# A change to a kernel

A Trainium2 kernel in Tile. Each change is traced through the code before it is run; then its result is given, and at the end why.

## The inputs

From the reference program:

~~~python
D_MODEL = 2048
BATCH = 1
SEQ = 256
DEPTH = 2
MIX_WIDTH = D_MODEL
A_HEAD_DIM = 64
A_WIDTH = 3 * D_MODEL // 8
A_Q_HEADS = A_WIDTH // A_HEAD_DIM
A_KV_HEADS = A_Q_HEADS // 3
A_GROUP = A_Q_HEADS // A_KV_HEADS
A_KV_WIDTH = A_KV_HEADS * A_HEAD_DIM
WINDOW = 128
ATTN_BLOCK = 128
ROPE_THETA = 500000.0
ROT_DIM = A_HEAD_DIM // 4
B_WIDTH = D_MODEL // 4
B_CONV_WIDTH = 31
C_HEAD_DIM = 128
C_HEADS = (MIX_WIDTH - A_WIDTH - B_WIDTH) // C_HEAD_DIM
C_WIDTH = C_HEADS * C_HEAD_DIM
C_CONV_WIDTH = 4
CHUNK = 64
EPS = 1e-6
MAX_POS_OFFSET = 4096
COL_SPLITS = (A_WIDTH, A_KV_WIDTH, A_KV_WIDTH, A_WIDTH,
              2 * B_WIDTH, B_WIDTH,
              3 * C_WIDTH, C_HEADS, C_HEADS, C_WIDTH)
IN_COLS = sum(COL_SPLITS)
kernel_name = "hybrid_swa_conformer_gdn_parallel"
_drawn_inputs = setup_inputs
def setup_inputs(seed: int = 0) -> dict:
    key = jax.random.key(seed)
    ks = jax.random.split(key, 24)
    nrm = jax.random.normal
    x = nrm(ks[0], (BATCH, SEQ, D_MODEL), jnp.float32)
    offset = jax.random.randint(ks[1], (BATCH, 1), 0, MAX_POS_OFFSET, dtype=jnp.int32)
    positions = (offset + jnp.arange(SEQ, dtype=jnp.int32)[None, :]).astype(jnp.int32)
    norm_w = 1.0 + 0.02 * nrm(ks[2], (DEPTH, D_MODEL))
    w_in = nrm(ks[3], (DEPTH, D_MODEL, IN_COLS)) * D_MODEL ** -0.5
    q_norm_w = 1.0 + 0.02 * nrm(ks[4], (DEPTH, A_HEAD_DIM))
    k_norm_w = 1.0 + 0.02 * nrm(ks[5], (DEPTH, A_HEAD_DIM))
    sinks = nrm(ks[6], (DEPTH, A_Q_HEADS))
    b_conv_w = nrm(ks[7], (DEPTH, B_CONV_WIDTH, B_WIDTH)) * B_CONV_WIDTH ** -0.5
    b_conv_b = 0.02 * nrm(ks[8], (DEPTH, B_WIDTH))
    b_ln_w = 1.0 + 0.02 * nrm(ks[9], (DEPTH, B_WIDTH))
    b_ln_b = 0.02 * nrm(ks[10], (DEPTH, B_WIDTH))
    b_pw_w = nrm(ks[11], (DEPTH, B_WIDTH, B_WIDTH)) * B_WIDTH ** -0.5
    b_pw_b = 0.02 * nrm(ks[12], (DEPTH, B_WIDTH))
    c_conv_w = nrm(ks[13], (DEPTH, C_CONV_WIDTH, 3 * C_WIDTH)) * C_CONV_WIDTH ** -0.5
    c_a_log = jnp.log(jax.random.uniform(ks[14], (DEPTH, C_HEADS), minval=1.0, maxval=16.0))
    dt = jnp.exp(jax.random.uniform(ks[15], (DEPTH, C_HEADS),
                                    minval=math.log(1e-3), maxval=math.log(1e-1)))
    c_dt_bias = dt + jnp.log(-jnp.expm1(-dt))
    c_onorm_w = 1.0 + 0.02 * nrm(ks[16], (DEPTH, C_HEAD_DIM))
    w_out = nrm(ks[17], (DEPTH, MIX_WIDTH, D_MODEL)) * MIX_WIDTH ** -0.5
    return {"x": x, "positions": positions, "norm_w": norm_w, "w_in": w_in,
            "q_norm_w": q_norm_w, "k_norm_w": k_norm_w, "sinks": sinks,
            "b_conv_w": b_conv_w, "b_conv_b": b_conv_b, "b_ln_w": b_ln_w,
            "b_ln_b": b_ln_b, "b_pw_w": b_pw_w, "b_pw_b": b_pw_b,
            "c_conv_w": c_conv_w, "c_a_log": c_a_log, "c_dt_bias": c_dt_bias,
            "c_onorm_w": c_onorm_w, "w_out": w_out}
def setup_inputs(seed=0):
    import zlib
    import numpy as np
    out = dict(_drawn_inputs(seed))
    spreads = {}
    factors = {'norm_w': 3.141,
     'q_norm_w': 8.0,
     'k_norm_w': 8.0,
     'sinks': 15.795,
     'b_conv_b': 5.644,
     'b_ln_w': 8.0,
     'b_ln_b': 8.0,
     'b_pw_b': 7.192,
     'c_onorm_w': 5.515}
    for name, (base, spread) in spreads.items():
        noise = np.random.default_rng([zlib.crc32(name.encode()), seed]).standard_normal(out[name].shape)
        drawn = base * np.exp(spread * noise) if base else spread * noise
        out[name] = __import__('jax').numpy.asarray(drawn.astype(out[name].dtype))
    for name, factor in factors.items():
        out[name] = (out[name] * factor).astype(out[name].dtype)
    return out
~~~

## The kernel

This version passes the check below. Parts that the changes do not touch are left out, as marked.

~~~python
import math
from contextlib import ExitStack
import concourse.bass as bass
import concourse.tile as tile
from concourse import mybir
from concourse._compat import with_exitstack
F32 = mybir.dt.float32
F32R = mybir.dt.float32r
I32 = mybir.dt.int32
AF = mybir.ActivationFunctionType
ALU = mybir.AluOpType
AX = mybir.AxisListType
PSUM = bass.MemoryType.PSUM
DRAM = bass.MemoryType.DRAM
P = 128
T = 256
D = 2048
KT = D // P
DEPTH = 2
EPS = 1e-6
HA, HKV, DA = 12, 4, 64
HC, DC = 6, 128
BT = 4
KB = 31
KC = 4
QA0, KA0, VA0, ZA0 = 0, 768, 1024, 1280
UB0, ZB0 = 2048, 3072
QC0, KC0, VC0 = 3584, 4352, 5120
BA0, ZC0 = 5888, 5900
NEG = -1.0e30
MAGIC = 12582912.0
TWO_PI = 2.0 * math.pi
CW1 = 6.28125
CW2 = 0.0019350051879882812
CW3 = TWO_PI - CW1 - CW2
PI_LOW = 3.1415925
INV_FREQ = [500000.0 ** (-(2.0 * j) / 16.0) for j in range(8)]
class Background:
    def __init__(self):
        self.chain, self.fill = [], []
    def pump(self, budget):
        for tasks in (self.chain, self.fill):
            while budget > 0 and tasks:
                try:
                    budget -= next(tasks[0])
                except StopIteration:
                    tasks.pop(0)
    def drain(self):
        self.pump(1e30)
@with_exitstack
def hybrid_trunk(ctx: ExitStack, tc: tile.TileContext, x, positions, norm_w, w_in, q_norm_w,
                 k_norm_w, sinks, b_conv_w, b_conv_b, b_ln_w, b_ln_b, b_pw_w, b_pw_b, c_conv_w,
                 c_a_log, c_dt_bias, c_onorm_w, w_out, out, dbg=None):
    nc = tc.nc
    V, S, G, PE = nc.vector, nc.scalar, nc.gpsimd, nc.tensor
    const = ctx.enter_context(tc.tile_pool(name="const", bufs=1))
    wp = ctx.enter_context(tc.tile_pool(name="wp", bufs=4))
    xp = ctx.enter_context(tc.tile_pool(name="xp", bufs=1))
    mp = ctx.enter_context(tc.tile_pool(name="mp", bufs=1))
    cp = ctx.enter_context(tc.tile_pool(name="cp", bufs=2))
    dp = ctx.enter_context(tc.tile_pool(name="dp", bufs=1, space=DRAM))
    pacc = ctx.enter_context(tc.tile_pool(name="pacc", bufs=3, space=PSUM))
    pmx = ctx.enter_context(tc.tile_pool(name="pmx", bufs=5, space=PSUM))
    uid = [0]
    def nm(s):
        uid[0] += 1
        return f"{s}_{uid[0]}"
    def big(shape, s, dt=F32):
        return mp.tile(shape, dt, tag="big", bufs=NBIG, name=nm(s))
    def mid(shape, s, dt=F32):
        return mp.tile(shape, dt, tag="mid", bufs=NMID, name=nm(s))
    def sml(shape, s, dt=F32):
        return mp.tile(shape, dt, tag="sml", bufs=NSML, name=nm(s))
    def cmp_(shape, s, dt=F32):
        return cp.tile(shape, dt, tag=s, bufs=2, name=nm(s))
    def bank(shape, s):
        return pmx.tile(shape, F32, tag="mx", name=nm(s))
    NBIG, NMID, NSML = 11, 8, 6
    def show(name, ap):
        if dbg is not None and name in dbg:
            nc.sync.dma_start(dbg[name], ap)
    ident = const.tile([P, P], F32, name="ident")
    G.memset(ident, 0.0)
    G.affine_select(out=ident, in_=ident, pattern=[[-1, P]], compare_op=ALU.not_equal, fill=1.0,
                    base=0, channel_multiplier=1)
    ones = const.tile([P, P], F32, name="ones")
    G.memset(ones, 1.0)
    onesr = const.tile([P, P], F32R, name="onesr")
    V.tensor_copy(onesr, ones)
    ucum = const.tile([P, P], F32, name="ucum")
    G.affine_select(out=ucum, in_=ones, pattern=[[1, P]], compare_op=ALU.is_ge, fill=0.0, base=0,
                    channel_multiplier=-1)
    lstr = const.tile([P, P], F32R, name="lstr")
    tmpc = const.tile([P, P], F32, name="tmpc")
    G.affine_select(out=tmpc, in_=ones, pattern=[[-1, P]], compare_op=ALU.is_gt, fill=0.0, base=0,
                    channel_multiplier=1)
    V.tensor_copy(lstr, tmpc)
    mask16 = const.tile([P, 4, 2, 16], F32, name="mask16")
    G.memset(mask16, 0.0)
    G.memset(mask16[:, :, 1, :], 1.0)
    G.affine_select(out=mask16, in_=mask16, pattern=[[-32, 4], [0, 2], [0, 16]],
# ... lines 102 to 104 left out
    amask = const.tile([P, 2, P], F32, name="amask")
# ... lines 106 to 110 left out
    mean_b = const.tile([P, P], F32, name="mean_b")
    G.memset(mean_b, 1.0 / 512.0)
    expo = const.tile([P, 2, 64], F32, name="expo")
    G.memset(expo[:, 0, :], -0.5)
    G.memset(expo[:, 1, :], 0.5)
    def power(dst, src, half, n):
        e = expo[:, half, :n]
        if len(src.shape) == 3:
            e = e.rearrange("p (a b) -> p a b", a=src.shape[1])
        G.tensor_tensor(dst, src, e, ALU.pow)
    prow = const.tile([66, P], F32, name="prow")
    for r0, a, r in ((0, norm_w, 32), (32, b_conv_b, 8), (40, b_ln_w, 8), (48, b_ln_b, 8),
                     (56, b_pw_b, 8), (64, c_onorm_w, 2)):
        S.dma_start(prow[r0:r0 + r, :], a.rearrange("l (k p) -> (l k) p", p=P))
    brow = mid([DEPTH * KB, 512], "brow")
    S.dma_start(brow, b_conv_w.rearrange("l k c -> (l k) c"))
    crow = [big([DEPTH * KC, 9 * P], "crow") for _ in range(2)]
    for i in range(2):
        S.dma_start(crow[i], c_conv_w.rearrange("l k c -> (l k) c")[:, 9 * P * i:9 * P * (i + 1)])
    qkw = const.tile([P, 2, DEPTH, DA], F32, name="qkw")
    S.dma_start(qkw[:, 0], q_norm_w.partition_broadcast(P))
    S.dma_start(qkw[:, 1], k_norm_w.partition_broadcast(P))
    snk = const.tile([P, DEPTH, HA], F32, name="snk")
    S.dma_start(snk, sinks.partition_broadcast(P))
    alog = const.tile([P, DEPTH, HC], F32, name="alog")
    S.dma_start(alog, c_a_log.partition_broadcast(P))
    dtb = const.tile([P, DEPTH, HC], F32, name="dtb")
    S.dma_start(dtb, c_dt_bias.partition_broadcast(P))
    posi = const.tile([P, 2], I32, name="posi")
    S.dma_start(posi, positions.rearrange("o (t p) -> p (o t)", p=P), allow_slow_non_contiguous=True)
    prm = const.tile([P, 66], F32, name="prm")
    cbt = const.tile([P, BT, DEPTH * KB], F32, name="cbt")
    cct = const.tile([P, 18, DEPTH * KC], F32, name="cct")
    def small_params():
        pt = bank([P, 512], "pt")
        PE.transpose(pt[:, :66], prow[:66, :], ident[:66, :66])
        V.tensor_copy(prm, pt[:, :66])
        pt = bank([P, BT, DEPTH * KB], "pt")
        for i in range(BT):
            PE.transpose(pt[:, i, :], brow[:, i * P:(i + 1) * P], ident[:62, :62])
        V.tensor_copy(cbt, pt)
        pt = bank([P, 18, DEPTH * KC], "pt")
        for i in range(18):
            PE.transpose(pt[:, i, :], crow[i // 9][:, (i % 9) * P:(i % 9 + 1) * P], ident[:8, :8])
        V.tensor_copy(cct, pt)
        V.tensor_scalar(prm[:, 40:56], prm[:, 40:56], 0.5, None, ALU.mult)
        V.tensor_scalar(qkw[:, 0], qkw[:, 0], DA ** -0.5, None, ALU.mult)
        S.activation(alog, alog, AF.Exp)
    cs = const.tile([P, 2, 2, 8], F32, name="cs")
    def rope_tables():
# ... lines 161 to 166 left out
        V.tensor_tensor(ang, posf.unsqueeze(2).to_broadcast([P, 2, 8]),
                        invf.unsqueeze(1).to_broadcast([P, 2, 8]), ALU.mult)
        for which, shift in ((0, math.pi / 2), (1, 0.0)):
            n = cmp_([P, 2, 8], "rn")
            r = cmp_([P, 2, 8], "rr")
            V.tensor_scalar(n, ang, 1.0 / TWO_PI, shift / TWO_PI, ALU.mult, ALU.add)
            V.tensor_scalar(n, n, MAGIC, None, ALU.add)
            V.tensor_scalar(n, n, MAGIC, None, ALU.subtract)
            V.scalar_tensor_tensor(r, n, -CW1, ang, ALU.mult, ALU.add)
            V.scalar_tensor_tensor(r, n, -CW2, r, ALU.mult, ALU.add)
            V.scalar_tensor_tensor(r, n, -CW3, r, ALU.mult, ALU.add)
            if shift:
                V.tensor_scalar(r, r, shift, None, ALU.add)
            V.tensor_scalar(r, r, PI_LOW, -PI_LOW, ALU.min, ALU.max)
            S.activation(cs[:, which], r, AF.Sin)
    def stage(parts, n):
        st = wp.tile([P, 8 * 268], F32, tag="st", bufs=3, name=nm("st"))
        v = st[:, :8 * n].rearrange("p (k c) -> p k c", k=8)
        for c0, src in parts:
            nc.sync.dma_start(v[:, :, c0:c0 + src.shape[2]], src)
        return v
    def split(v):
        k, n = v.shape[1], v.shape[2]
        hi = wp.tile([P, 4 * 268], F32R, tag="wh", bufs=4, name=nm("wh"))
        lo = wp.tile([P, 4 * 268], F32R, tag="wl", bufs=4, name=nm("wl"))
        hi = hi[:, :k * n].rearrange("p (k c) -> p k c", k=k)
        lo = lo[:, :k * n].rearrange("p (k c) -> p k c", k=k)
        S.activation(hi, v, AF.Copy)
        V.tensor_tensor(lo, v, hi.bitcast(F32), ALU.subtract)
        return hi, lo
    bg = Background()
    BUD = {"ub": 1.2, "va": 1.3, "c": 0.5, "a": 1.2, "g": 1.2, "out": 1.3}
    ACT_TAPS = 3
    def mm3(acc, wh, wl, ah, al, first, last):
        PE.matmul(acc, wh, ah, start=first, stop=False, skip_group_check=True)
        PE.matmul(acc, wh, al, start=False, stop=False, skip_group_check=True)
        PE.matmul(acc, wl, ah, start=False, stop=last, skip_group_check=True)
    def granules(parts_of):
        for s in range(2):
            v, = [stage(*parts_of(s))]
            for g in range(2):
                yield 8 * s + 4 * g, split(v[:, 4 * g:4 * g + 4, :])
    def channel_block(src, col, act, kind):
        acc = pacc.tile([P, 2, T], F32, tag="acc", name=nm("acc"))
        w = src.rearrange("(k p) c -> p k c", p=P)
        for k0, (hi, lo) in granules(
                lambda s: ([(0, w[:, 8 * s:8 * s + 8, col:col + 256])], 256)):
            for c in range(2):
                cc = slice(c * P, (c + 1) * P)
                for k in range(4):
                    ah, al = act(k0 + k)
                    mm3(acc[:, c, :], hi[:, k, cc], lo[:, k, cc], ah, al,
                        k0 + k == 0 and c == 0, k0 + k == KT - 1)
            bg.pump(BUD[kind])
        return acc
    def token_block(src, cols, act, kind):
        n = sum(b for _, b in cols)
        accs = [pacc.tile([P, 512], F32, tag="acc", name=nm("acc")) for _ in range(2)]
        w = src.rearrange("(k p) c -> p k c", p=P)
        if n <= 268:
            def parts(s):
                r, c0 = [], 0
                for a, b in cols:
                    r.append((c0, w[:, 8 * s:8 * s + 8, a:a + b]))
                    c0 += b
                return r, n
            gr = granules(parts)
            step = 4
        else:
            col = cols[0][0]
            def gen():
                for s in range(4):
                    st = wp.tile([P, 8 * 268], F32, tag="st", bufs=3, name=nm("st"))
                    v = st[:, :2048].rearrange("p (k c) -> p k c", k=4)
                    nc.sync.dma_start(v, w[:, 4 * s:4 * s + 4, col:col + 512])
                    for g in range(2):
                        yield 4 * s + 2 * g, split(v[:, 2 * g:2 * g + 2, :])
            gr = gen()
            step = 2
        for k0, (hi, lo) in gr:
            for k in range(step):
                ah, al = act(k0 + k)
                for tb in range(2):
                    ts = slice(tb * P, (tb + 1) * P)
                    acc = accs[tb][:, :n]
                    f, e = k0 + k == 0, k0 + k == KT - 1
                    PE.matmul(acc, ah[:, ts], hi[:, k, :], start=f, stop=False)
                    PE.matmul(acc, ah[:, ts], lo[:, k, :], start=False, stop=False)
                    PE.matmul(acc, al[:, ts], hi[:, k, :], start=False, stop=e)
            bg.pump(BUD[kind])
        return accs
    xscr = dp.tile([KT // 2, P, 2 * T], F32, name="xscr")
    xh, xl, ssq = {}, {}, {}
    def set_x(l, i, xt):
        nc.sync.dma_start(xscr[i], xt.rearrange("p a t -> p (a t)"))
        for c in range(2):
            k = 2 * i + c
            nw = prm[:, l * KT + k:l * KT + k + 1]
            h = xp.tile([P, T], F32R, tag=f"xh{k}", name=nm("xh"))
            lo = xp.tile([P, T], F32R, tag=f"xl{k}", name=nm("xl"))
            S.activation(h, xt[:, c, :], AF.Copy, scale=nw)
            V.scalar_tensor_tensor(lo, xt[:, c, :], nw, h.bitcast(F32), ALU.mult, ALU.subtract)
            xh[k], xl[k] = h, lo
        sq = mid([P, 2, T], "sq")
        S.activation(sq, xt, AF.Square)
        if i == 0:
            acc = cp.tile([P, 2, T], F32, tag="ssq", bufs=1, name=nm("ssq"))
# ... lines 274 to 277 left out
    def row_of(col, f, name):
        dg = mid([P, 2, P], "dg")
        for tb in range(2):
            V.tensor_scalar(dg[:, tb, :], ident, col[:, tb:tb + 1], f, ALU.mult, ALU.mult)
        ps = bank([P, T], "rowp")
        PE.matmul(ps, ones, dg.rearrange("p a t -> p (a t)"), start=True, stop=True)
        r = cp.tile([P, T], F32, tag=name, bufs=1, name=nm(name)) if name == "hrow" else \
            mid([P, T], name)
        V.tensor_copy(r, ps)
        return r
    def norm_scale(l):
        ps = bank([P, 2], "ssp")
        for tb in range(2):
            for c in range(2):
                PE.matmul(ps[:, tb:tb + 1], ssq[l][:, c, tb * P:(tb + 1) * P], ones[:, 0:1],
                          start=(c == 0), stop=(c == 1))
        m = cmp_([P, 2], "msq")
        V.tensor_scalar(m, ps, 1.0 / D, EPS, ALU.mult, ALU.add)
        rstd = cmp_([P, 2], "rstd")
        power(rstd, m, 0, 2)
        return rstd, row_of(rstd, 0.5, "hrow")
    def bc2(row):
        return row.unsqueeze(1).to_broadcast([P, 2, T])
    def half_silu(dst, hx):
        th = mid([P, 2, T], "th")
        S.activation(th, hx, AF.Tanh)
        V.scalar_tensor_tensor(dst, th, 1.0, hx, ALU.add, ALU.mult)
    def layer(l):
        win, wout = w_in[l], w_out[l]
        act = lambda k: (xh[k], xl[k])
        scale = {}
        def get_scale():
            if not scale:
                scale["rstd"], scale["hrow"] = norm_scale(l)
            return scale["rstd"], scale["hrow"]
        def proj(col, kind):
            acc = channel_block(win, col, act, kind)
            _, hrow = get_scale()
            z = mid([P, 2, T], "z")
            V.tensor_tensor(z, acc, bc2(hrow), ALU.mult)
            return z
        res = {}
        bh = big([P, BT, T], "bh")
        halves = [proj(UB0 + 256 * i, "ub") for i in range(2)]
        for i in range(2):
            g = proj(UB0 + 512 + 256 * i, "ub")
            th = mid([P, 2, T], "th")
            S.activation(th, g, AF.Tanh)
            V.scalar_tensor_tensor(bh[:, 2 * i:2 * i + 2, :], th, 1.0, halves[i], ALU.add,
                                   ALU.mult)
        show(f"bh{l}", bh)
        bg.fill.append(mixer_b(l, bh, res))
        accs = token_block(win, [(VA0, 256), (BA0, 12)], act, "va")
        rstd, hrow = get_scale()
        va = mp.tile([P, 2, HKV, DA], F32, tag="va", bufs=1, name=nm("va"))
        ba = cmp_([P, 2, 2 * HC], "ba")
        for tb in range(2):
            S.activation(va[:, tb].rearrange("p h d -> p (h d)"), accs[tb][:, :256], AF.Copy,
                         scale=rstd[:, tb:tb + 1])
            S.activation(ba[:, tb, :], accs[tb][:, 256:268], AF.Copy, scale=rstd[:, tb:tb + 1])
        beta2, g = c_scalars(l, ba)
        show(f"g{l}", g)
        kT = big([P, HC, T], "ckT")
        ssk = cmp_([P, 2, HC], "ssk")
        ssqq = cmp_([P, 2, HC], "ssqq")
        def conv(ct, z, dst):
            ca = mid([P, 2, T], "ca")
            for c in range(2):
                w = cct[:, ct + c, l * KC:(l + 1) * KC]
                S.activation(ca[:, c, :], z[:, c, :], AF.Copy, scale=w[:, 3:4])
                for s in range(1, 4):
                    V.scalar_tensor_tensor(ca[:, c, s:], z[:, c, :T - s], w[:, 3 - s:4 - s],
                                           ca[:, c, s:], ALU.mult, ALU.add)
            half_silu(dst, ca)
        def sums(src, dst, h0):
            ps = bank([P, 2, 2, DC], "tsum")
            for c in range(2):
                for tb in range(2):
                    PE.transpose(ps[:, c, tb, :], src[:, h0 + c, tb * P:(tb + 1) * P], ident)
            for c in range(2):
                for tb in range(2):
                    junk = cmp_([P, DC], "junk")
                    S.activation(junk, ps[:, c, tb, :], AF.Square,
                                 accum_out=dst[:, tb, h0 + c:h0 + c + 1])
        qs = big([P, 2, HA, DA], "aqs")
        ks = mid([P, 2, HKV, DA], "aks")
        ssa = cmp_([P, 2, HA + HKV], "ssa")
        def qk_block(blk):
            accs = token_block(win, [(512 * blk, 512)], act, "a")
            for tb in range(2):
                r = rstd[:, tb:tb + 1]
                if blk == 0:
                    S.activation(qs[:, tb, 0:8, :].rearrange("p h d -> p (h d)"), accs[tb],
                                 AF.Copy, scale=r)
                else:
                    S.activation(qs[:, tb, 8:12, :].rearrange("p h d -> p (h d)"),
                                 accs[tb][:, :256], AF.Copy, scale=r)
                    S.activation(ks[:, tb].rearrange("p h d -> p (h d)"), accs[tb][:, 256:],
                                 AF.Copy, scale=r)
                sq = mid([P, 8, DA], "asq")
                S.activation(sq.rearrange("p h d -> p (h d)"), accs[tb], AF.Square, scale=r)
                V.tensor_reduce(ssa[:, tb, 8 * blk:8 * blk + 8], sq, AX.X, ALU.add)
        for i in range(3):
            z = proj(KC0 + 256 * i, "c")
            conv(6 + 2 * i, z, kT[:, 2 * i:2 * i + 2, :])
            sums(kT, ssk, 2 * i)
        sk = cmp_([P, 2, HC], "sk")
        V.tensor_scalar(sk, ssk, EPS, None, ALU.add)
        nk = cmp_([P, 2, HC], "nk")
        power(nk, sk, 1, 2 * HC)
        tj = cmp_([P, 2, HC], "tj")
        V.reciprocal(tj, sk)
        V.scalar_tensor_tensor(tj, tj, 0.5, beta2, ALU.mult, ALU.mult)
        qk_block(0)
        qT = big([P, HC, T], "cqT")
        for i in range(3):
            z = proj(QC0 + 256 * i, "c")
            conv(2 * i, z, qT[:, 2 * i:2 * i + 2, :])
            sums(qT, ssqq, 2 * i)
        qk_block(1)
        bg.chain.append(mixer_a(l, qs, ks, va, ssa, res))
        vr = big([P, 2, HC, DC], "cvr")
        for i in range(3):
            z = proj(VC0 + 256 * i, "c")
            vt = mid([P, 2, T], "vt")
            conv(12 + 2 * i, z, vt)
            ps = bank([P, 2, 2, DC], "vtp")
            for c in range(2):
                for tb in range(2):
                    PE.transpose(ps[:, c, tb, :], vt[:, c, tb * P:(tb + 1) * P], ident)
            V.tensor_tensor(
                vr[:, :, 2 * i:2 * i + 2, :].rearrange("p t h d -> p h t d"), ps,
                nk[:, :, 2 * i:2 * i + 2].rearrange("p t h -> p h t").unsqueeze(3)
                .to_broadcast([P, 2, 2, DC]), ALU.mult)
        show(f"kT{l}", kT)
        show(f"qT{l}", qT)
        show(f"vr{l}", vr)
        bg.chain.append(mixer_c(l, qT, kT, vr, tj, g, ssqq, res))
        y = {}
        for key, n, col, k0 in (("a", 6, ZA0, 0), ("b", 4, ZB0, 6), ("c", 6, ZC0, 10)):
            s = big([P, n, T], "s" + key)
            for i in range(n // 2):
                z = proj(col + 256 * i, "g")
                half_silu(s[:, 2 * i:2 * i + 2, :], z)
            bg.fill.append(gated(key, n, k0, s, res, y))
        bg.drain()
        for i in range(KT // 2):
            xt = xp.tile([P, 2, T], F32, tag="xt", bufs=3, name=nm("xt"))
            nc.scalar.dma_start(xt.rearrange("p a t -> p (a t)"), xscr[i])
            acc = channel_block(wout, 256 * i, lambda k: y[k], "out")
            V.tensor_tensor(xt, xt, acc, ALU.add)
            if l + 1 < DEPTH:
                set_x(l + 1, i, xt)
            else:
                ps = bank([P, 2, 2, P], "otp")
                for tb in range(2):
                    for c in range(2):
                        PE.transpose(ps[:, tb, c, :], xt[:, c, tb * P:(tb + 1) * P], ident)
                ot = mid([P, 2, 256], "ot")
                S.activation(ot, ps.rearrange("p t c q -> p t (c q)"), AF.Copy)
                nc.sync.dma_start(
                    out[0].rearrange("(t p) c -> p t c", p=P)[:, :, 256 * i:256 * i + 256], ot)
    def gated(key, n, k0, s, res, y):
        while key not in res:
            bg.chain and bg.pump(0.1)
        o = res.pop(key)
        yh = big([P, n, T], "yh", F32R)
        yl = big([P, n, T], "yl", F32R)
# ... lines 446 to 453 left out
    def mixer_b(l, h, res):
        acc = big([P, BT, T], "bacc")
# ... lines 456 to 474 left out
        show(f"bconv{l}", acc)
        s2 = mid([P, 2, T], "s2")
        V.tensor_tensor(s2, acc[:, 0:2, :], acc[:, 2:4, :], ALU.add)
        mu = bank([P, T], "mu")
# ... lines 479 to 490 left out
        m = cmp_([P, 2], "bvar")
        V.tensor_scalar(m, ps, EPS, None, ALU.add)
        r = cmp_([P, 2], "brs")
        power(r, m, 0, 2)
# ... lines 495 to 512 left out
        for half in range(2):
            st = wp.tile([P, 8 * 268], F32, tag="st", bufs=3, name=nm("st"))
            v = st[:, :1024].rearrange("p (k c) -> p k c", k=4)
            nc.sync.dma_start(v, w[:, :, 256 * half:256 * half + 256])
            wh, wl = split(v)
            ps = bank([P, 2, T], "pwp")
            for c in range(2):
                for k in range(4):
                    cc = slice(c * P, (c + 1) * P)
                    mm3(ps[:, c, :], wh[:, k, cc], wl[:, k, cc], sh[:, k, :], sl[:, k, :],
                        c == 0 and k == 0, k == 3)
            for c in range(2):
# ... lines 525 to 530 left out
    def c_scalars(l, ba):
        beta2 = cmp_([P, 2, HC], "beta2")
        S.activation(beta2, ba[:, :, 0:HC], AF.Tanh, scale=0.5)
        V.tensor_scalar(beta2, beta2, 1.0, None, ALU.add)
        xa = cmp_([P, 2, HC], "xa")
        V.tensor_tensor(xa, ba[:, :, HC:], dtb[:, l].unsqueeze(1).to_broadcast([P, 2, HC]),
# ... lines 537 to 541 left out
        yv = cmp_([P, 2, HC], "ya")
        V.tensor_scalar(yv, u, 1.0, None, ALU.add)
        ln = cmp_([P, 2, HC], "lna")
        S.activation(ln, yv, AF.Ln)
        e = cmp_([P, 2, HC], "ea")
        V.tensor_scalar(e, yv, 1.0, None, ALU.subtract)
        V.tensor_tensor(e, u, e, ALU.subtract)
        ry = cmp_([P, 2, HC], "rya")
# ... lines 550 to 554 left out
        V.scalar_tensor_tensor(g, ln, -1.0, alog[:, l].unsqueeze(1).to_broadcast([P, 2, HC]),
                               ALU.mult, ALU.mult)
        return beta2, g
    def mixer_c(l, qT, kT, vr, tj, g, ssq_, res):
        gh = cmp_([P, 2, HC], "gh", F32R)
# ... lines 560 to 565 left out
        tp = bank([P, HC], "tailp")
        PE.matmul(tp, lstr, gh[:, 0, :], start=True, stop=False)
        PE.matmul(tp, lstr, gl[:, 0, :], start=False, stop=True)
        V.tensor_copy(tail, tp)
        for tb in range(2):
# ... lines 571 to 602 left out
        for h in range(HC):
            ps = bank([P, 2, T], "gram")
            PE.matmul(ps[:, 0, :], kT[:, h, 0:P], kT[:, h, :], start=True, stop=True)
            PE.matmul(ps[:, 1, :], kT[:, h, 0:P], qT[:, h, :], start=True, stop=True)
            V.tensor_tensor(kk0[:, h, :], ps[:, 0, :], e0[:, h, :], ALU.mult)
            V.tensor_tensor(kq0[:, h, :], ps[:, 1, :], e0[:, h, :], ALU.mult)
            yield 0.7
        for h0 in range(0, HC, 2):
            ps = bank([P, 2, 2, P], "gram")
            for h in range(2):
                PE.matmul(ps[:, h, 0, :], kT[:, h0 + h, P:], kT[:, h0 + h, P:], start=True, stop=True)
                PE.matmul(ps[:, h, 1, :], kT[:, h0 + h, P:], qT[:, h0 + h, P:], start=True, stop=True)
            V.tensor_tensor(k1[:, h0:h0 + 2], ps,
                            e1[:, h0:h0 + 2, :].unsqueeze(2).to_broadcast([P, 2, 2, P]), ALU.mult)
# ... lines 617 to 619 left out
        scr = dp.tile([8, 2, HC, 16, 16], F32, tag="scr", bufs=1, name=nm("scr"))
        for b in range(8):
            for tb in range(2):
                bs = slice(16 * b, 16 * b + 16)
                nc.sync.dma_start(scr[b, tb].rearrange("h j i -> j h i"), yd[tb][bs, :, bs])
        yb = sml([96, 16, 16], "yb")
        nc.sync.dma_start(yb.rearrange("p j i -> p (j i)"),
                          scr.rearrange("b t h j i -> (b t h) (j i)"))
        mt = big([P, 2 * HC, P], "mt")
        G.memset(mt, 0.0)
        m16 = sml([P, 2 * HC, 32], "m16")
        G.memset(m16, 0.0)
        bt = big([P, 2 * HC, P], "bt")
        mk = mask16.rearrange("p a b c -> p (a b c)").unsqueeze(1).to_broadcast([P, HC, P])
        for tb in range(2):
            G.tensor_tensor(bt[:, tb * HC:(tb + 1) * HC, :], yd[tb], mk, ALU.mult)
        mb = sml([96, 16, 16], "mb")
        V.memset(mb, 0.0)
        V.memset(mb.rearrange("p j i -> p (j i)")[:, 0:256:17], 1.0)
        yield 0.3
        tmp = sml([96, 256], "tmp")
        for i in range(1, 16):
            t = tmp[:, :i * i].rearrange("p (c j) -> p c j", c=i)
            V.tensor_tensor(t, mb[:, :i, :i].rearrange("p j c -> p c j"),
                            yb[:, :i, i].unsqueeze(1).to_broadcast([96, i, i]), ALU.mult)
            V.tensor_reduce(mb[:, i, :i], t, AX.X, ALU.add, negate=True)
            yield 0.3
        mbt = sml([96, 16, 16], "mbt")
        V.tensor_copy(mbt, mb.rearrange("p j c -> p c j"))
        scr2 = dp.tile([2, 8, 2 * HC, 16, 16], F32, tag="scr2", bufs=1, name=nm("scr2"))
# ... lines 650 to 659 left out
        for u in range(2 * HC):
            PE.matmul(pp[:, u, :], bt[:, u, :], m16[:, u, :], start=True, stop=True)
        p16 = sml([P, 2 * HC, 32], "p16s")
        S.activation(p16, pp, AF.Copy)
        up = bank([P, 2 * HC, 32], "u16")
        for u in range(2 * HC):
            PE.matmul(up[:, u, :], mt[:, u, :], p16[:, u, :], start=True, stop=True)
        m32 = sml([P, 2 * HC, 32], "m32")
        V.tensor_tensor(m32, m16, up, ALU.subtract)
        yield 1.0
# ... lines 670 to 673 left out
        def yt(u, rows, cols):
            return yd[u // HC][rows, u % HC, cols]
        un = sml([P, 2 * HC, 32], "un")
        p32 = sml([P, 2 * HC, 32], "p32")
        ab = [(slice(64 * e, 64 * e + 32), slice(64 * e + 32, 64 * e + 64)) for e in range(2)]
        pps = [bank([P, 2 * HC, 32], "p32p") for _ in range(2)]
        for u in range(2 * HC):
            for (a, b), pp in zip(ab, pps):
                PE.matmul(pp[b, u, :], yt(u, a, b), m32[a, u, :], start=True, stop=True)
        for (a, b), pp in zip(ab, pps):
            S.activation(p32[b], pp[b], AF.Copy)
        ups = [bank([P, 2 * HC, 32], "u32p") for _ in range(2)]
        for u in range(2 * HC):
            for (a, b), up in zip(ab, ups):
                PE.matmul(up[b, u, :], mt[b, u, b], p32[b, u, :], start=True, stop=True)
        for (a, b), up in zip(ab, ups):
            S.activation(un[b], up[b], AF.Copy, scale=-1.0)
# ... lines 691 to 697 left out
        S.activation(m64[32:64, :, 0:32], un[32:64], AF.Copy)
        lo, hi = slice(0, 64), slice(64, 128)
        for g_ in range(2):
            us = slice(g_ * HC, (g_ + 1) * HC)
            pp = bank([P, HC, 64], "p64p")
            for u in range(HC):
                PE.matmul(pp[hi, u, :], yt(g_ * HC + u, lo, hi), m64[:, g_ * HC + u, :],
                          start=True, stop=True)
            S.activation(p64[hi, us, :], pp[hi], AF.Copy)
            up = bank([P, HC, 64], "u64p")
            for u in range(HC):
                PE.matmul(up[lo, u, :], p64[hi, g_ * HC + u, :], mt[hi, g_ * HC + u, hi],
                          start=True, stop=True)
            S.activation(mt[lo, us, hi], up[lo], AF.Copy, scale=-1.0)
            yield 0.3
        show(f"mt{l}", mt)
        z = big([P, 2, HC, DC], "cz")
        sco = cmp_([P, 2, HC], "sco")
        rq = cmp_([P, 2, HC], "rq")
        V.tensor_scalar(rq, ssq_, EPS, None, ALU.add)
        power(rq, rq, 0, 2 * HC)
        V.tensor_scalar(rq, rq, DC ** -0.5, None, ALU.mult)
        os_ = vr
        sso = cmp_([P, 2, HC], "sso")
        for tb in range(2):
            for hh in range(2):
                hs = slice(3 * hh, 3 * hh + 3)
                if tb:
                    ps = bank([P, 3, DC], "cr")
                    for h in range(3):
                        PE.matmul(ps[:, h, :], kk0[:, 3 * hh + h, P:], z[:, 0, 3 * hh + h, :],
                                  start=True, stop=True)
                    V.tensor_tensor(vr[:, 1, hs, :], vr[:, 1, hs, :], ps, ALU.subtract)
                ps = bank([P, 3, DC], "cz")
                for h in range(3):
                    PE.matmul(ps[:, h, :], mt[:, tb * HC + 3 * hh + h, :],
                              vr[:, tb, 3 * hh + h, :], start=True, stop=True)
                S.activation(z[:, tb, hs, :], ps, AF.Copy)
                yield 0.5
            for hh in range(2):
                hs = slice(3 * hh, 3 * hh + 3)
                ps = bank([P, 3, DC], "co")
                for h in range(3):
                    hd = 3 * hh + h
                    if tb == 0:
                        PE.matmul(ps[:, h, :], kq0[:, hd, 0:P], z[:, 0, hd, :], start=True, stop=True)
                    else:
                        PE.matmul(ps[:, h, :], kq0[:, hd, P:], z[:, 0, hd, :], start=True, stop=False)
                        PE.matmul(ps[:, h, :], k1[:, hd, 1, :], z[:, 1, hd, :], start=False, stop=True)
                for h in range(3):
                    junk = cmp_([P, DC], "junk")
# ... lines 749 to 772 left out
    def mixer_a(l, qs, ks, va, ssa, res):
        H = HA + HKV
# ... lines 775 to 787 left out
        for a, n in ((qs, HA), (ks, HKV)):
            x1, x2 = a[:, :, :, 0:8], a[:, :, :, 8:16]
            cb = cs[:, 0].unsqueeze(2).to_broadcast([P, 2, n, 8])
            sb = cs[:, 1].unsqueeze(2).to_broadcast([P, 2, n, 8])
            t = mid([P, 2, n, 8], "rt1")
            t2 = mid([P, 2, n, 8], "rt2")
            G.tensor_tensor(t, x2, sb, ALU.mult)
            G.tensor_tensor(t2, x1, sb, ALU.mult)
# ... lines 796 to 805 left out
        for src, dst, n in ((qs, qT, HA // 2), (kd, kT, HKV)):
            v = src.rearrange("p t a d -> p t (a d)") if src is qs else \
                src.rearrange("p t h a d -> p t (h a d)")
            for i0 in range(0, n, 2):
                ps = bank([P, 2, T], "qkt")
                for i in range(2):
                    for tb in range(2):
                        PE.transpose(ps[:, i, tb * P:(tb + 1) * P],
                                     v[:, tb, (i0 + i) * P:(i0 + i + 1) * P], ident)
                S.activation(dst[:, i0:i0 + 2, :], ps, AF.Copy)
                yield 0.2
        mx = cmp_([P, HA, 2], "amx")
        nm_ = cmp_([P, HA, 2], "anm")
        den = cmp_([P, HA, 2], "aden")
        ex = cmp_([P, HA, 2], "aex")
        am = amask.rearrange("p a b -> p (a b)")
        o = big([P, HA // 2, T], "oa")
        for pr in range(HA // 2):
            s2 = []
            for r in range(2):
                h = 2 * pr + r
                kv = h // 3
                rs = slice(64 * r, 64 * r + 64)
                ps = bank([P, 384], "sc")
                PE.matmul(ps[:, 0:P], qT[rs, pr, 0:P], kT[rs, kv, 0:P], start=True, stop=True)
                PE.matmul(ps[:, P:], qT[rs, pr, P:], kT[rs, kv, :], start=True, stop=True)
                s = mid([P, 384], "sm")
                sk = snk[:, l, h:h + 1]
                V.tensor_tensor_reduce(s[:, 0:P], ps[:, 0:P], amask[:, 1, :], 1.0, sk, ALU.add,
                                       ALU.max, mx[:, h, 0:1])
                V.tensor_tensor_reduce(s[:, P:], ps[:, P:], am, 1.0, sk, ALU.add, ALU.max,
                                       mx[:, h, 1:2])
                s2.append(s)
                yield 0.8
            hs = slice(2 * pr, 2 * pr + 2)
            V.tensor_scalar(nm_[:, hs, :], mx[:, hs, :], -1.0, None, ALU.mult)
            V.tensor_tensor(ex[:, hs, :], nm_[:, hs, :],
                            snk[:, l, hs].unsqueeze(2).to_broadcast([P, 2, 2]), ALU.add)
            S.activation(ex[:, hs, :], ex[:, hs, :], AF.Exp)
            for r in range(2):
                h = 2 * pr + r
                for b, seg in ((0, slice(0, P)), (1, slice(P, 384))):
                    S.activation(s2[r][:, seg], s2[r][:, seg], AF.Exp, bias=nm_[:, h, b:b + 1],
                                 accum_out=den[:, h, b:b + 1])
            V.tensor_tensor(den[:, hs, :], den[:, hs, :], ex[:, hs, :], ALU.add)
            V.reciprocal(den[:, hs, :], den[:, hs, :])
            op = bank([P, T], "ov")
            for r in range(2):
                h = 2 * pr + r
                kv = h // 3
                s = s2[r]
                for b, seg in ((0, slice(0, P)), (1, slice(P, 384))):
                    S.activation(s[:, seg], s[:, seg], AF.Copy, scale=den[:, h, b:b + 1])
                ps = bank([P, 3, P], "ptp")
                for j in range(3):
                    PE.transpose(ps[:, j, :], s[:, j * P:(j + 1) * P], ident)
                pt = mid([P, 3, P], "pts")
                S.activation(pt, ps, AF.Copy)
                rs = slice(64 * r, 64 * r + 64)
                PE.matmul(op[rs, 0:P], va[:, 0, kv, :], pt[:, 0, :], start=True, stop=True)
                PE.matmul(op[rs, P:], va[:, 0, kv, :], pt[:, 1, :], start=True, stop=False)
                PE.matmul(op[rs, P:], va[:, 1, kv, :], pt[:, 2, :], start=False, stop=True)
                yield 0.8
            S.activation(o[:, pr, :], op, AF.Copy)
        show(f"oa{l}", o)
        res["a"] = o
    small_params()
    rope_tables()
    xv = x[0].rearrange("(t p) c -> p t c", p=P)
    for j in range(4):
        xc = big([P, 2, 512], "xc")
        nc.sync.dma_start(xc, xv[:, :, 512 * j:512 * j + 512])
        for c0 in range(2):
            ps = bank([P, 2, T], "xtp")
            for c in range(2):
                for tb in range(2):
                    q = (2 * c0 + c) * P
                    PE.transpose(ps[:, c, tb * P:(tb + 1) * P], xc[:, tb, q:q + P], ident)
            xt = big([P, 2, T], "xt0")
            V.tensor_copy(xt, ps)
# ... lines 886 to 888 left out
_INS = ['x', 'positions', 'norm_w', 'w_in', 'q_norm_w', 'k_norm_w', 'sinks', 'b_conv_w', 'b_conv_b',
        'b_ln_w', 'b_ln_b', 'b_pw_w', 'b_pw_b', 'c_conv_w', 'c_a_log', 'c_dt_bias', 'c_onorm_w',
        'w_out']
_OUTS = [((1, T, D), 'float32')]
def kernel(**inputs):
# ... lines 894 to 900 left out
    for name in _INS:
        a = _np.ascontiguousarray(inputs[name])
        arrays[f"in_{name}_dram"] = a
        args.append(nc.dram_tensor(f"in_{name}_dram", a.shape, _mybir.dt.from_np(a.dtype), kind="ExternalInput").ap())
    for i, (shape, dtype) in enumerate(_OUTS):
        dt = _mybir.dt.from_np(_np.dtype(dtype))
        args.append(nc.dram_tensor(f"out_{i}_dram", shape, dt, kind="ExternalOutput").ap())
    with _tile.TileContext(nc) as tc:
        hybrid_trunk(tc, *args)
    r = _run(nc, [arrays], core_ids=[0])
    got = tuple(r.results[0][f"out_{i}_dram"] for i in range(len(_OUTS)))
    return got[0]
~~~

## The check

Each version is built for the chip and then run in the instruction-level simulator with its race detector on. The run must end, and the outputs must be finite and agree with the reference within bounds. A version can fail by a data race, a semaphore race, a deadlock, NaN or inf, wrong values, a read of memory that it has not written, or a refusal by the build. The simulator fills memory that was never written with NaN and refuses most reads of bytes that still belong to an earlier tile. Tile gives a tile its slot at its first write; tiles of one tag take their slots in the order in which the code first writes them, while other ready work may be reordered; a deadlock over slots is found when the kernel is built.

## Change 1, to the kernel above

~~~diff
--- before.py
+++ after.py
@@ -45,6 +45,10 @@
                     budget -= next(tasks[0])
                 except StopIteration:
                     tasks.pop(0)
+    def run_chain(self):
+        while self.chain:
+            for _ in self.chain.pop(0):
+                pass
     def drain(self):
         self.pump(1e30)
 @with_exitstack
@@ -69,13 +73,15 @@
         return mp.tile(shape, dt, tag="big", bufs=NBIG, name=nm(s))
     def mid(shape, s, dt=F32):
         return mp.tile(shape, dt, tag="mid", bufs=NMID, name=nm(s))
+    def prj(shape, s, dt=F32):
+        return mp.tile(shape, dt, tag=s, bufs=2, name=nm(s))
     def sml(shape, s, dt=F32):
         return mp.tile(shape, dt, tag="sml", bufs=NSML, name=nm(s))
     def cmp_(shape, s, dt=F32):
         return cp.tile(shape, dt, tag=s, bufs=2, name=nm(s))
     def bank(shape, s):
         return pmx.tile(shape, F32, tag="mx", name=nm(s))
-    NBIG, NMID, NSML = 11, 8, 6
+    NBIG, NMID, NSML, WB = 10, 4, 9, 3
     def show(name, ap):
         if dbg is not None and name in dbg:
             nc.sync.dma_start(dbg[name], ap)
@@ -187,8 +193,8 @@
         return v
     def split(v):
         k, n = v.shape[1], v.shape[2]
-        hi = wp.tile([P, 4 * 268], F32R, tag="wh", bufs=4, name=nm("wh"))
-        lo = wp.tile([P, 4 * 268], F32R, tag="wl", bufs=4, name=nm("wl"))
+        hi = wp.tile([P, 4 * 268], F32R, tag="wh", bufs=WB, name=nm("wh"))
+        lo = wp.tile([P, 4 * 268], F32R, tag="wl", bufs=WB, name=nm("wl"))
         hi = hi[:, :k * n].rearrange("p (k c) -> p k c", k=k)
         lo = lo[:, :k * n].rearrange("p (k c) -> p k c", k=k)
         S.activation(hi, v, AF.Copy)
@@ -197,6 +203,7 @@
     bg = Background()
     BUD = {"ub": 1.2, "va": 1.3, "c": 0.5, "a": 1.2, "g": 1.2, "out": 1.3}
     ACT_TAPS = 3
+    IMM = True
     def mm3(acc, wh, wl, ah, al, first, last):
         PE.matmul(acc, wh, ah, start=first, stop=False, skip_group_check=True)
         PE.matmul(acc, wh, al, start=False, stop=False, skip_group_check=True)
@@ -299,7 +306,7 @@
     def bc2(row):
         return row.unsqueeze(1).to_broadcast([P, 2, T])
     def half_silu(dst, hx):
-        th = mid([P, 2, T], "th")
+        th = prj([P, 2, T], "th")
         S.activation(th, hx, AF.Tanh)
         V.scalar_tensor_tensor(dst, th, 1.0, hx, ALU.add, ALU.mult)
     def layer(l):
@@ -310,21 +317,23 @@
             if not scale:
                 scale["rstd"], scale["hrow"] = norm_scale(l)
             return scale["rstd"], scale["hrow"]
-        def proj(col, kind):
+        def proj(col, kind, z=None):
             acc = channel_block(win, col, act, kind)
             _, hrow = get_scale()
-            z = mid([P, 2, T], "z")
+            if z is None:
+                z = prj([P, 2, T], "z")
             V.tensor_tensor(z, acc, bc2(hrow), ALU.mult)
             return z
         res = {}
         bh = big([P, BT, T], "bh")
-        halves = [proj(UB0 + 256 * i, "ub") for i in range(2)]
+        for i in range(2):
+            proj(UB0 + 256 * i, "ub", bh[:, 2 * i:2 * i + 2, :])
         for i in range(2):
             g = proj(UB0 + 512 + 256 * i, "ub")
-            th = mid([P, 2, T], "th")
+            th = prj([P, 2, T], "th")
             S.activation(th, g, AF.Tanh)
-            V.scalar_tensor_tensor(bh[:, 2 * i:2 * i + 2, :], th, 1.0, halves[i], ALU.add,
-                                   ALU.mult)
+            bi = bh[:, 2 * i:2 * i + 2, :]
+            V.scalar_tensor_tensor(bi, th, 1.0, bi, ALU.add, ALU.mult)
         show(f"bh{l}", bh)
         bg.fill.append(mixer_b(l, bh, res))
         accs = token_block(win, [(VA0, 256), (BA0, 12)], act, "va")
@@ -341,7 +350,7 @@
         ssk = cmp_([P, 2, HC], "ssk")
         ssqq = cmp_([P, 2, HC], "ssqq")
         def conv(ct, z, dst):
-            ca = mid([P, 2, T], "ca")
+            ca = prj([P, 2, T], "ca")
             for c in range(2):
                 w = cct[:, ct + c, l * KC:(l + 1) * KC]
                 S.activation(ca[:, c, :], z[:, c, :], AF.Copy, scale=w[:, 3:4])
@@ -396,6 +405,7 @@
             sums(qT, ssqq, 2 * i)
         qk_block(1)
         bg.chain.append(mixer_a(l, qs, ks, va, ssa, res))
+        if IMM: bg.run_chain()
         vr = big([P, 2, HC, DC], "cvr")
         for i in range(3):
             z = proj(VC0 + 256 * i, "c")
@@ -413,6 +423,7 @@
         show(f"qT{l}", qT)
         show(f"vr{l}", vr)
         bg.chain.append(mixer_c(l, qT, kT, vr, tj, g, ssqq, res))
+        if IMM: bg.run_chain()
         y = {}
         for key, n, col, k0 in (("a", 6, ZA0, 0), ("b", 4, ZB0, 6), ("c", 6, ZC0, 10)):
             s = big([P, n, T], "s" + key)
@@ -829,7 +840,7 @@
                 ps = bank([P, 384], "sc")
                 PE.matmul(ps[:, 0:P], qT[rs, pr, 0:P], kT[rs, kv, 0:P], start=True, stop=True)
                 PE.matmul(ps[:, P:], qT[rs, pr, P:], kT[rs, kv, :], start=True, stop=True)
-                s = mid([P, 384], "sm")
+                s = sml([P, 384], "sm")
                 sk = snk[:, l, h:h + 1]
                 V.tensor_tensor_reduce(s[:, 0:P], ps[:, 0:P], amask[:, 1, :], 1.0, sk, ALU.add,
                                        ALU.max, mx[:, h, 0:1])
@@ -859,7 +870,7 @@
                 ps = bank([P, 3, P], "ptp")
                 for j in range(3):
                     PE.transpose(ps[:, j, :], s[:, j * P:(j + 1) * P], ident)
-                pt = mid([P, 3, P], "pts")
+                pt = sml([P, 3, P], "pts")
                 S.activation(pt, ps, AF.Copy)
                 rs = slice(64 * r, 64 * r + 64)
                 PE.matmul(op[rs, 0:P], va[:, 0, kv, :], pt[:, 0, :], start=True, stop=True)
~~~

### Trace

1. The diff, hunk by hunk.
 - `run_chain` in `Background`: empties `chain`, exhausting each generator.
 - `prj`: tags "th", "z" and "ca", two slots each, in pool `mp`. `NBIG` 11→10, `NMID` 8→4, `NSML` 6→9, `WB` = 3.
 - `split`: tags "wh" and "wl" go from 4 slots to 3.
 - `IMM = True`.
 - `half_silu`: `th` moves from "mid" to tag "th".
 - `proj`: optional destination `z`; otherwise tag "z".
 - u-half: `halves` is gone, the two products go into `bh`, and the gate works in place.
 - `conv`: `ca` moves to its own tag.
 - `run_chain` after `mixer_a` is queued, and again after `mixer_c` is queued.
 - `mixer_a`: "sm" and "pts" move from "mid" to "sml".

2. New names: are all bound before use? `WB` and `IMM` are assigned in `hybrid_trunk` before any `layer` call, and `prj` stands before `half_silu`, `proj` and `conv`. `bg` exists before `layer`. All are bound.

3. Space, in bytes per partition. The "big" slot is at least `[P, 6, 256]` F32, 6144; "mid" is at least `[P, 2, T]`, 2048; "sml" holds `m16`, 12·32·4 = 1536, and `s` and `pts` are 384·4 = 1536, so the moved tiles do not enlarge it. Savings: 6144 + 4·2048 + 2·4·268·4 (8576) = 22912. Additions: 3·2·2048 = 12288 and 3·1536 = 4608, together 16896. By the printed shapes the net is 6016 fewer.

4. `bh` in place. First trip: `proj(UB0, "ub", bh[:, 0:2, :])` ends with `V.tensor_tensor(z, acc, bc2(hrow), ALU.mult)`, with one PSUM input and one SBUF input, which VectorE may take. The second trip fills `bh[:, 2:4, :]`. Then for i = 0, g is a fresh "z", `th` = tanh(g), and `bi` = (th + 1)·bi. Does the in-place form read an overwritten element? Output and input have the same addresses element for element, and the Trainium skill's VectorE warning concerns partial overlap in a 2-port mode with a single source; this op has two tensor inputs. The old formula was (th + 1)·halves[i], so the value is the same. The read of `bi` after its write is a dependency on one Tile tile, which Tile orders.

5. Slots of "z", "th" and "ca". A "c" trip: z written, `ca` written from z, `th` written from `ca`, `dst` written from `th` and `ca`. No pump lies between the write of z and its last read; the pump is inside `channel_block`, before z. Each tag has at most one live tile at a new first write, so two slots suffice. The g trips with `half_silu` have the same form.

6. Three slots of "wh"/"wl". A granule's hi and lo are last read before `bg.pump(BUD[kind])`, and the generator calls `split` again only on the next trip. `mixer_b` may split during the pump, but its `mm3` loops read that pair with no yield before the loops end. One pair is live at a time, so three cannot block. The "st" count is unchanged.

7. Does `run_chain` run a mixer before its inputs exist? `mixer_a` takes `qs`, `ks`, `va` and `ssa`; blocks 0 and 1 have written all heads before the append. `mixer_c` takes `vr`, `tj`, `g` and `ssqq`, with `vr` filled by three trips before. After each call `chain` is empty. Then `while key not in res` in `gated`: could it spin on an empty chain? Key "a" is set by `mixer_a`. `mixer_b` was put in `fill` before any `gated`, and `pump` pops from index 0 only at StopIteration, so it has ended before `gated` starts. Key "c" comes from the exhausted `mixer_c`, though the line storing it is not printed. No spin follows.

8. "sml" in `mixer_a`: per pair two `s` and two `pt`, with the old pair dead before the next. About four against nine. `mixer_c` no longer overlaps it, and its own tiles previously fitted six.

9. "big" with 10. In `mixer_a`, taking `qs`, `kd`, `qT` and `kT` as big: ckT, cqT, qs, kd, aqT is 5; then ckT, cqT, aqT, akT, oa is 5. `mixer_b` may add a few. In `mixer_c`, with `mixer_b` finished: ckT, cqT, vr, oa, the b output, e0, e1, kk0, kq0 is 9 if e0 and e1 are both big; `k1` comes after e0's last read, so 9 again. Later vr, oa, b, kk0, kq0, k1, mt, bt is 8, with z after bt is dead. The declarations of e0, e1, kk0, kq0, yd and m64 are left out, so this is an estimate.

10. Is `mixer_b` finished by then? `run_chain` does not pump `fill`. Budget before `mixer_a`: 4·1.3 + 12·0.5 + 8·1.2 + 12·0.5 + 8·1.2 = 36.4; another 12·0.5 = 6 before `mixer_c`. Its cost is partly left out. In the old code `pump` served `chain` before `fill`, so an unfinished `mixer_b` would also have kept its tiles through most of `mixer_c`, beside the s tiles of the g phase. At z that was vr, oa, b, kk0, kq0, k1, mt, z and up to three s tiles: 11 against 11. That old overlap leaves little room for several b tiles. The new order traces `mixer_c` before any s tile, removing up to three, while the limit falls by one.

11. The g phase: oa, b, c, sa, sb, sc is 6, plus one yh/yl pair is 8; each finished gate frees its source and s tile. At the end six y tiles remain. `gated` is partly left out.

12. "mid" with 4. Remaining printed users: `sq`, `dg` and row, `aks`, `asq`, `vt`, `s2`, `rt1`, `rt2`, `ot`. In `mixer_a`, ks, rt1 and rt2 make 3. In `qk_block(1)`, ks and asq make 2. `vt` is alone, since ca and th left the tag. The peak inside `mixer_b` and `mixer_c` is not fully printed; a fifth live tile there would be a slot deadlock at build, but no printed line shows one.

13. PSUM: `pacc` and "mx" counts are unchanged; running the mixers alone reduces interleaving of "mx" tiles.

14. Weighing. Values, space and ordering close on printed lines. The only faults left are slot deadlocks in "mid" (4) or "big" (10), each needing unseen live tiles. The riskiest access is the new first write of `k1` in `mixer_c` against ten big slots, closed by e0's last read in the preceding head loop. The forecast is a pass, with deadlock as the main alternative.

Verdict before the run: it passes the check (chance of passing: 76 in 100).

### Result

The version passed the check.

## Why change 1 passed

A near version deadlocked:

~~~text
DeadlockException: Deadlock detected!
Tile xt_728_5031 (needed by I-5032, InstDMACopy from kernel.py::428) is waiting for a slot of tag 'xt' of pool 'xp' (bufs=3); all of that tag's slots are held by xt_676_4634, xt_694_4767, xt_711_4899.
Tile z_117_739 (needed by I-740, InstTensorTensor from kernel.py::319) is waiting for a slot of tag 'z' of pool 'mp' (bufs=2); all of that tag's slots are held by z_105_620, z_93_501.
Tile acc_133_867 (needed by I-878, InstMatmult from kernel.py::255) is waiting for a slot of tag 'acc' of pool 'pacc' (bufs=3); all of that tag's slots are held by acc_106_622, acc_119_744, acc_132_866.
[cut]
~~~

From that version to this one:

~~~diff
--- before.py
+++ after.py
@@ -46,4 +46,8 @@
                 except StopIteration:
                     tasks.pop(0)
+    def run_chain(self):
+        while self.chain:
+            for _ in self.chain.pop(0):
+                pass
     def drain(self):
         self.pump(1e30)
@@ -200,4 +204,5 @@
     BUD = {"ub": 1.2, "va": 1.3, "c": 0.5, "a": 1.2, "g": 1.2, "out": 1.3}
     ACT_TAPS = 3
+    IMM = True
     def mm3(acc, wh, wl, ah, al, first, last):
         PE.matmul(acc, wh, ah, start=first, stop=False, skip_group_check=True)
@@ -313,19 +318,21 @@
                 scale["rstd"], scale["hrow"] = norm_scale(l)
             return scale["rstd"], scale["hrow"]
-        def proj(col, kind):
+        def proj(col, kind, z=None):
             acc = channel_block(win, col, act, kind)
             _, hrow = get_scale()
-            z = prj([P, 2, T], "z")
+            if z is None:
+                z = prj([P, 2, T], "z")
             V.tensor_tensor(z, acc, bc2(hrow), ALU.mult)
             return z
         res = {}
         bh = big([P, BT, T], "bh")
-        halves = [proj(UB0 + 256 * i, "ub") for i in range(2)]
+        for i in range(2):
+            proj(UB0 + 256 * i, "ub", bh[:, 2 * i:2 * i + 2, :])
         for i in range(2):
             g = proj(UB0 + 512 + 256 * i, "ub")
             th = prj([P, 2, T], "th")
             S.activation(th, g, AF.Tanh)
-            V.scalar_tensor_tensor(bh[:, 2 * i:2 * i + 2, :], th, 1.0, halves[i], ALU.add,
-                                   ALU.mult)
+            bi = bh[:, 2 * i:2 * i + 2, :]
+            V.scalar_tensor_tensor(bi, th, 1.0, bi, ALU.add, ALU.mult)
         show(f"bh{l}", bh)
         bg.fill.append(mixer_b(l, bh, res))
@@ -399,4 +406,5 @@
         qk_block(1)
         bg.chain.append(mixer_a(l, qs, ks, va, ssa, res))
+        if IMM: bg.run_chain()
         vr = big([P, 2, HC, DC], "cvr")
         for i in range(3):
@@ -416,4 +424,5 @@
         show(f"vr{l}", vr)
         bg.chain.append(mixer_c(l, qT, kT, vr, tj, g, ssqq, res))
+        if IMM: bg.run_chain()
         y = {}
         for key, n, col, k0 in (("a", 6, ZA0, 0), ("b", 4, ZB0, 6), ("c", 6, ZC0, 10)):
~~~

The tightest place is the new tag "z" with two slots. In the near version `halves = [proj(UB0 + 256 * i, "ub") for i in range(2)]` put both u products in that tag and kept them until the gate. The first `g = proj(...)` then needed a third slot, while the reads that would free the first two come after that g. The message names it: z_117_739, needed by InstTensorTensor, waits for slots held by z_105_620 and z_93_501.

Here `proj(UB0 + 256 * i, "ub", bh[:, 2 * i:2 * i + 2, :])` writes the products into the "big" tile `bh`, which the near version also had, so they take no z slot. g then lives alone in the tag until `S.activation(th, g, AF.Tanh)`, its last read; the gate `V.scalar_tensor_tensor(bi, th, 1.0, bi, ALU.add, ALU.mult)` that follows reads `th` and reads and writes the same elements of `bh`. The older kernel kept `halves` in "mid" with 8 slots.

The acc wait is likely a consequence: the unwritten z leaves its accumulator unread, and later ones pile up in three slots. The xt wait is likely downstream too; the rest of the message is cut.

The rule, from the check's statement and the message: a tile whose slots are all held by tiles released only by later work that itself needs the waiting tile deadlocks at build. Whether the version would pass without `run_chain` was not run.

On a chip. No chip run of this version is shown, and a pass in the simulator leaves that open.

The trace in hindsight. Step 5 decided it, with step 4: at most one "z" tile is live at a new first write. Step 14 instead ranks `k1` in the "big" tag as riskiest; the near message names "z".

Step 8 is false in "mixer_c no longer overlaps it": both sat in `bg.chain`, where `pump` runs `tasks[0]` to its end, so they did not overlap before either.

Step 12's "Remaining printed users" omits `brow = mid([DEPTH * KB, 512], "brow")`.

Steps 9, 10, 11 and 12 rested partly on left-out lines. The pass settles that ten "big" and four "mid" slots do not deadlock.

To carry over. When tiles move from a shared tag to a small tag of their own, count how many of that tag are still to be read when the next one is first written, including tiles kept in a Python list.
